# A change to a kernel

A Trainium2 kernel in raw Bass. Each change is traced through the code before it is run; then its result is given, and at the end why.

## The inputs

From the reference program:

~~~python
D_MODEL = 1024
BATCH = 1
SEQ = 512
DEPTH = 2
CONV_DIM = 512
CONV_WIDTH = 3
RET_HEADS = 4
RET_HEAD_DIM = 128
RET_DIM = RET_HEADS * RET_HEAD_DIM
GLA_HEADS = 4
GLA_KEY_HEAD_DIM = 64
GLA_VAL_HEAD_DIM = 128
GLA_KEY_DIM = GLA_HEADS * GLA_KEY_HEAD_DIM
GLA_VAL_DIM = GLA_HEADS * GLA_VAL_HEAD_DIM
GLA_GATE_RANK = 16
GLA_GATE_TAU = 16.0
N_BRANCHES = 3
CHUNK = 64
D_FF = (((8 * D_MODEL + 2) // 3 + 255) // 256) * 256
ROPE_BASE = 10000.0
EPS = 1e-6
IN_COLS = 3 * CONV_DIM + 4 * RET_DIM + 2 * GLA_KEY_DIM + 2 * GLA_VAL_DIM + GLA_GATE_RANK + N_BRANCHES * D_MODEL
DEPTH_2 = 1
HEAD_DIM = 64
D_MIX = D_MODEL
N_HEADS_A = (D_MIX // 2) // HEAD_DIM
N_KV_A = 2
N_HEADS_B = (D_MIX // 2) // HEAD_DIM
DILATED_CONFIGS = ((128, 1), (512, 4), (2048, 16))
Q_BLOCK = 128
GRID_W = 64
ROPE_THETA = 10000.0
D_FF_2 = 2816
NEG_INF = -1e30
A_Q = N_HEADS_A * HEAD_DIM
A_KV = N_KV_A * HEAD_DIM
B_QKV = N_HEADS_B * HEAD_DIM
QKV_COLS = A_Q + 2 * A_KV + 3 * B_QKV
def setup_inputs(seed=0):
    out = dict(first_inputs(seed))
    for name, value in second_inputs(seed + 1).items():
        if name != "x":
            out[name + "_2"] = value
    return out
def setup_inputs(seed=0):
    import zlib
    import numpy as np
    out = dict(_drawn_inputs(seed))
    spreads = {}
    factors = {'ffn1_pre_g_2': 7.795,
     'ffn1_post_g_2': 8.0,
     'mix_pre_g_2': 4.294,
     'mix_post_g_2': 21.3,
     'q_norm_g_2': 8.0,
     'k_norm_g_2': 8.0,
     'ffn2_pre_g_2': 36.863,
     'ffn2_post_g_2': 51.389}
    for name, (base, spread) in spreads.items():
        noise = np.random.default_rng([zlib.crc32(name.encode()), seed]).standard_normal(out[name].shape)
        drawn = base * np.exp(spread * noise) if base else spread * noise
        out[name] = __import__('jax').numpy.asarray(drawn.astype(out[name].dtype))
    for name, factor in factors.items():
        out[name] = (out[name] * factor).astype(out[name].dtype)
    return out
~~~

## The kernel

This version passes the check below. Parts that the changes do not touch are left out, as marked.

~~~python
import math
from contextlib import ExitStack
import numpy as np
import concourse.bass as bass
from concourse import mybir
F32 = mybir.dt.float32
F32R = mybir.dt.float32r
I32 = mybir.dt.int32
U32 = mybir.dt.uint32
ACT = mybir.ActivationFunctionType
ALU = mybir.AluOpType
AX = mybir.AxisListType
CONSTS = 16 * 4
EXP_LN = "natural_log_exp_and_others"
P = 128
T = 512
TT = T // P
D = 1024
KD = D // P
LAYERS = 2
EPS = 1e-6
CONV, RET, GKEY, GVAL, RANK = 512, 512, 256, 512, 16
HEADS = 4
DFF = 2816
FT = DFF // P
HD = 64
NEG = -1e30
LEVELS = (1, 128, 64, 32, 16, 8, 4, 2, 256, 512)
MASKED = LEVELS[1:8]
HALF = P // 2
Q_IN = 6
Q_S = 4
TH = T // 2
LAG = 2
# ... lines 35 to 41 stand in the diff
AHEAD = RING - 1
N_HEAD = 40
N_GATE = 12
# ... lines 45 to 61 left out
P_CONV, P_RETGN, P_GLAGN, P_BA, P_WGA = 32, 44, 48, 52, 54
N_PAR = P_WGA + KD * RANK
H_FIRST, H_F1POST, H_MPRE, H_MPOST, H_F2PRE, H_F2POST, H_QN, H_KN = 0, 8, 16, 24, 32, 40, 48, 49
# ... lines 65 to 72 stand in the diff
    def n(self, p):
        return self.quads * 4 + (self.s + p)
    def slot(self, p):
# ... lines 76 to 82 left out
class Outs:
    def __init__(self, quads, s=0):
        self.quads, self.s = quads, s
    def bank(self, e):
        return (self.s + e) % 4
    def uses(self, e):
        return self.quads + (self.s + e) // 4
# ... lines 90 to 92 left out
    def __init__(self, sem, per, credit=0):
        self.sem, self.per, self.credit = sem, per, credit
    def upto(self, inst, n):
        return inst * self.per + (self.credit + n)
class Use:
    def __init__(self, mem, drained, filled, n):
# ... lines 99 to 105 stand in the diff
        if h >= 1:
            layer += [(f"out{3 + h}", 7)]
        if h >= 2:
            layer += [(f"var{2 + h}", 6)]
    layer += [("out7", 7), ("var6", 6), ("var7", 6), ("post0a", 7), ("post0b", 7), ("pre1", 7), ("post1a", 7), ("post1b", 7)]
# ... lines 111 to 115 left out
    for key, b in layer:
        table[key] = (b, used[b])
# ... lines 118 to 120 left out
    for key, b in second:
        table[key] = (b, used[b])
        used[b] += 1
    return table, per
def build(nc, dram):
    ctx = ExitStack()
    with ctx:
        top = [(nc.sbuf_base + 127) // 128 * 128]
        def place(name, shape, dt=F32, offset=None):
            size = 4 * math.prod(shape[1:])
            if offset is None:
                offset = top[0]
                top[0] += (size + 31) // 32 * 32
                assert top[0] <= nc.sbuf_usable_end, name
            return nc.alloc_sbuf_tensor_at(name, shape, dt, offset=offset)
# ... lines 136 to 138 left out
        u_lo = place("u_lo", [P, KD, T], F32R)
        raw = place("raw", [P, RAW, BLK])
        w_hi = place("w_hi", [P, RING, BLK], F32R)
        w_lo = place("w_lo", [P, RING, BLK], F32R)
        sq_consts = place("sq_consts", [P, N_SQ, P])
        gla_masks = place("gla_masks", [P, len(MASKED), HALF])
        ret_cos = place("ret_cos", [P, T])
        ret_sin = place("ret_sin", [P, T])
        r = place("r", [P, T])
        r_tm = place("r_tm", [P, TT])
        acc = place("acc", [P, T])
        par_all = place("par_all", [P, LAYERS, N_PAR])
        par = place("par", [P, N_PAR])
        par2 = place("par2", [P, N_PAR2])
        inv_freq = place("inv_freq", [P, 1])
        wa2_all = place("wa2_all", [2 * RANK, LAYERS, GKEY])
        wa2 = place("wa2", [2 * RANK, GKEY])
        v_sum = place("v_sum", [P, TT, HEADS])
# ... lines 157 to 163 stand in the diff
        KB = 1024
        place("arena", [P, 88 * KB // 4])
        def region(name, shape, kb, dt=F32):
            assert kb * KB + 4 * math.prod(shape[1:]) <= 88 * KB, name
            return place(name, shape, dt, arena + int(kb * KB))
        sq_x = region("sq_x", [P, KD, T], 0)
        mix_out = region("mix_out", [P, KD, T], 0)
        ffn_out = place("ffn_out", [P, KD, T], F32, u_hi_at)
# ... lines 172 to 174 left out
        s_diag = region("s_diag", [P, HEADS, T], 16)
        s_off = region("s_off", [P, HEADS, 768], 24)
        g_v = region("g_v", [P, TT, GVAL], 36)
        ga_t = region("ga_t", [2 * RANK, T], 44)
        hn_r = region("hn_r", [P, 2, T], 44)
        g_cum = region("g_cum", [P, 2, T], 48)
# ... lines 181 to 188 stand in the diff
        c_b = region("c_b", [P, T], 79)
        z_b = region("z_b", [P, 2, T], 81)
        rot_in = region("rot_in", [P, 2, T], 48)
        rot_s = region("rot_s", [P, 2, T], 52)
        y_b = region("y_b", [P, HEADS, T], 48)
        y_c = region("y_c", [P, HEADS, T], 56)
        r_q = region("r_q", [P, HEADS, T], 64)
        r_k = region("r_k", [P, HEADS, T], 72)
        r_v = region("r_v", [P, TT, RET], 80)
        ret_mask = region("ret_mask", [P, HEADS, T], 36)
# ... lines 199 to 239 left out
        ps = [ctx.enter_context(nc.psum_tensor(f"bank{b}", [P, T], F32)) for b in range(8)]
# ... lines 241 to 259 left out
        drained = [sem(f"drained{b}") for b in range(8)]
        filled = [sem(f"filled{b}") for b in range(8)]
        def ev(name, per, credit=0):
            return Event(sem(name), per, credit)
# ... lines 264 to 268 left out
        r_done = ev("r_done", 3)
        out_sq = ev("out_sq", KD + 1)
        t_done = ev("t_done", 2 * (KD - 1))
        half_done = ev("half_done", 1)
# ... lines 273 to 289 stand in the diff
        y_hi = ev("y_hi", 12)
        y_lo = ev("y_lo", 12)
# ... lines 292 to 322 left out
        def side(key, li=None):
            b, n = side_table[key]
            return Use(ps[b], drained[b], filled[b], n if li is None else li * side_per[b] + n)
# ... lines 326 to 340 left out
        def pe_block(pe, bl, p, ou, e, in_hi, in_lo, k0=0, kn=KD, first=True, last=True, each_k=None):
# ... lines 342 to 345 left out
            for k in range(kn):
# ... lines 347 to 349 left out
                mm = three(ps[b][:, :], w_hi[:, s, w], w_lo[:, s, w], in_hi[:, k0 + k, :], in_lo[:, k0 + k, :],
# ... lines 351 to 379 left out
        def pe_sums_pre(pe, key, s, li=None):
# ... lines 381 to 384 left out
        def pe_sums_half(pe, key, s, hf, paired, li=None):
# ... lines 386 to 421 left out
        def pe_down_end(pe, bl, p, ou, e, key, s, li=None):
# ... lines 423 to 443 left out
        def pe_project_end(pe, bl, p, ou, e, in_hi, in_lo, key, s, li=None):
# ... lines 445 to 461 left out
        def pe_sums_tm(pe, key, li=None):
# ... lines 463 to 490 left out
        def act_rsqrt(act, key, li=None, half=False):
# ... lines 492 to 498 left out
        def act_rsqrt_half(act, key, hf, li=None, half=False):
# ... lines 500 to 543 left out
        def act_rsqrt_tm(act, key, li=None):
# ... lines 545 to 639 left out
        def pe_ffn(pe, s, f, bl, ou, pre, post, li=None, more=True):
# ... lines 641 to 664 left out
        def act_ffn(act, s, f, bl, ou, pre, post, li=None, half=False, next_gains=None):
# ... lines 666 to 690 left out
        def dve_ffn(dve, s, f, bl, ou, post_gains, next_gains=None):
            def up(j):
                b, o = turn(bl, ou, j, N_UP, N_UP)
                for i in range(2):
                    if not isinstance(j, int) or i > 0:
                        dve_split(dve, b, 2 * i + AHEAD)
                    else:
                        dve_split(dve, b, 1 + AHEAD)
                        dve.wait_ge(r_done.sem, r_done.upto(s, 1))
# ... lines 700 to 708 left out
                    dve.wait_ge(drained[o.bank(2 * i + 1)], o.uses(2 * i + 1) + 2)
# ... lines 710 to 717 left out
            for m in range(KD - 1):
                for q in range(3):
                    dve_split(dve, b1, 3 * m + q + AHEAD)
# ... lines 721 to 735 stand in the diff
            return slice(HD * (h % 2), HD * (h % 2) + HD)
        def tok(i, n=1):
            return slice(i * P, (i + n) * P)
# ... lines 739 to 746 left out
        def dilated_part(j):
            h, pair = j % 2, slice(j // 2 % 2 * 2, j // 2 % 2 * 2 + 2)
            of, lo, st = (d_q, d_q_lo, d_q_st) if j < 4 else (d_k, d_k_lo[h], d_k_st)
            rows = head_rows(h)
            return of[rows, pair, :], lo[rows, pair, :], st[h][rows, pair, :]
# ... lines 752 to 756 left out
        def _(sp):
# ... lines 758 to 760 left out
            def load(bl, p, col, size):
                if isinstance(col, int):
                    src = dram["weights"][:, col:col + size]
                else:
                    src = dram["weights"][:, bass.ds(sp.snap(col), size)]
# ... lines 766 to 778 left out
            with sp.Fori(0, LAYERS) as li:
                bl, col = Blocks(li * (N_LAYER // 4)), li * COLS_LAYER
                for i in range(N_HEAD):
                    load(bl, i, col + i * BLK, BLK)
                    if i == RV + 3:
                        src = side("out3", li)
                        sp.wait_ge(src.drained, src.n + 2)
                        sp.dma_start(ret_mask[:, :, :], dram["ret_mask"]).then_inc(masks_in, 16)
                with sp.Fori(0, GATE_TURNS) as j:
                    at = N_HEAD * BLK
                    for i in range(N_GATE):
                        size = BLK if i % 2 == 0 else BLK // 2
# ... lines 791 to 800 left out
            for i in range(N_QKV + KD):
# ... lines 802 to 805 left out
                if 12 <= i < 17:
# ... lines 807 to 809 left out
                    for h in range(2):
                        rows, other = head_rows(h), head_rows(1 - h)
                        sp.dma_start(st[h][other].bitcast(F32), (lo[h][rows] if j < 4 else st[h][rows]).bitcast(F32)).then_inc(dense_stacked, 16)
                if i == N_QKV + AHEAD + RAW - 1:
# ... lines 814 to 816 left out
                    for h in range(2):
                        rows, other = head_rows(h), head_rows(1 - h)
                        sp.dma_start(d_q_st[h][other].bitcast(F32), d_q_lo[rows, :, :].bitcast(F32)).then_inc(dilated_stacked, 16)
                        sp.dma_start(d_k_st[h][other].bitcast(F32), d_k_st[h][rows].bitcast(F32)).then_inc(dilated_stacked, 16)
            ffn(bl.on(N_QKV + KD), col + (N_QKV + KD) * BLK)
            for i in range(2 * KD):
                k, cols = K_ORDER[i % KD], token_half(i // KD)
                sp.wait_ge(x_ready.sem, x_ready.upto(7, i + 1))
                sp.dma_start(dram["out"][:, k, cols], x[:, k, cols]).then_inc(stored, 16)
            sp.wait_ge(stored, 16 * 2 * KD)
        @block.gpsimd
        def _(pool):
            credits = [(lo_split, RAW), (block_done, RING)] + [(d, 1) for d in drained]
            for i, (free, n) in enumerate(credits):
                nc.gpsimd.memset(wait_cell[:, i:i + 1], 0.0).then_inc(free, n)
            nc.gpsimd.memset(warm_r[:, :].bitcast(F32), 0.0).then_inc(warm_set, 1)
            for i in range(X_PARTS):
                pool.wait_ge(x_in[i], 16)
                c = len(credits) + i
                last = KD if i == X_PARTS - 1 else 0
# ... lines 837 to 851 stand in the diff
                    pool.wait_ge(rot_c.sem, rot_c.upto(li, i + 1))
                    nc.gpsimd.tensor_tensor(to, to, rot_s[:, i % 2, :], ALU.add).then_inc(rot_y.sem, 1)
# ... lines 854 to 856 left out
            for i in range(13):
                to, e, tab = rope_tile(i)
                if i < 5:
                    pool.wait_ge(q_n.sem, q_n.upto(0, i + 1))
                else:
                    pool.wait_ge(drained[ou.bank(e)], ou.uses(e) + 2)
                nc.gpsimd.tensor_tensor(to, q_in[:, i % Q_IN, :], rope_tab[:, tab, :], ALU.mult).then_inc(rope_c.sem, 1)
                pool.wait_ge(rope_z.sem, rope_z.upto(0, i + 1))
                pool.wait_ge(rope_c.sem, rope_c.upto(0, i + 1))
                nc.gpsimd.tensor_tensor(to, to, q_s[:, i % Q_S, :], ALU.add).then_inc(rope_y.sem, 1)
            pool.wait_ge(dense_stacked, 160)
            pool.wait_ge(rope_y.sem, 13)
            for h in range(2):
                nc.gpsimd.memset(d_k_lo[h][head_rows(1 - h), :, :].bitcast(F32), 0.0).then_inc(dilated_cleared, 1)
            for j in range(8):
                of, lo, st = dilated_part(j)
                pool.wait_ge(qk_hi.sem, 10 + j + 1)
# ... lines 874 to 909 stand in the diff
                def add(kt, qt, n, s, first=False, last=False):
                    return nc.tensor.matmul(use.mem[:, tok(qt, n)], g_v[:, kt, tok(h)], s, start=first, stop=last)
                for i in range(TT):
                    add(i, i, 1, s_diag[:, h, tok(i)], i == 0)
                add(0, 1, 1, s_off[:, h, 0:128])
                add(2, 3, 1, s_off[:, h, 128:256])
                add(0, 2, 2, s_off[:, h, 256:512])
                add(1, 2, 2, s_off[:, h, 512:768], last=True).then_inc(use.filled, 1)
            def ret_scores(h, li):
# ... lines 919 to 921 left out
                nc.tensor.matmul(use.mem[:, :], r_k[:, h, tok(0)], r_q[:, h, :], start=True, stop=True).then_inc(use.filled, 1)
                use = side(f"s{h}1", li)
                pe.wait_ge(use.drained, use.n + 1)
                nc.tensor.matmul(use.mem[:, 0:384], r_k[:, h, tok(1)], r_q[:, h, tok(1, 3)], start=True, stop=True)
                nc.tensor.matmul(use.mem[:, 384:512], r_k[:, h, tok(3)], r_q[:, h, tok(3)], start=True, stop=True).then_inc(use.filled, 1)
                use = side(f"s{h}2", li)
                pe.wait_ge(use.drained, use.n + 1)
                nc.tensor.matmul(use.mem[:, 0:256], r_k[:, h, tok(2)], r_q[:, h, tok(2, 2)], start=True, stop=True).then_inc(use.filled, 1)
            def ret_out(h, li):
                for i in range(3):
                    src = side(f"s{h}{i}", li)
# ... lines 933 to 938 left out
                for kt, a, b in ((0, 0, 512), (1, 512, 896), (2, 896, 1152), (3, 1152, 1280)):
                    mm = nc.tensor.matmul(use.mem[:, tok(kt, TT - kt)], r_v[:, kt, tok(h)], s[:, a:b], start=kt == 0, stop=kt == 3)
# ... lines 941 to 946 left out
            def layer(li):
# ... lines 948 to 959 left out
                for k in range(KD):
                    nc.tensor.matmul(use.mem[:, :], ga_w[:, k, :], u_hi[:, k, :], start=k == 0, stop=False)
                    mm = nc.tensor.matmul(use.mem[:, :], ga_w[:, k, :], u_lo[:, k, :], start=False, stop=k == KD - 1)
                mm.then_inc(use.filled, 1)
                pe_values(pe, bl, GV, ou, GV)
                src = side("ga", li)
                pe.wait_ge(src.drained, src.n + 2)
                pe.wait_ge(par_done.sem, par_done.upto(li, 2))
                for t in range(2):
# ... lines 969 to 983 stand in the diff
                        gla_out(i - 1, li)
                    if 2 <= i <= 5:
                        head_var(i - 2, li)
                pe_values(pe, bl, RV, ou, RV)
                for h in range(HEADS):
# ... lines 989 to 1082 left out
            def weigh(u):
# ... lines 1084 to 1089 left out
                src = side(f"pt{u}")
# ... lines 1091 to 1094 left out
                for j in range(TT):
                    mm = nc.tensor.matmul(use.mem[:, 0:HD], prob_t[:, u % 2, tok(j)], v[:, j, c:c + HD], start=j == 0, stop=j == TT - 1)
# ... lines 1097 to 1105 left out
            for k in range(KD):
                e = N_QKV + 64 + k
                if k == 0:
                    src = side("o62")
                    pe.wait_ge(src.drained, src.n + 2)
                    src = side("o63")
                    pe.wait_ge(src.drained, src.n + 2)
                pe.wait_ge(drained[ou.bank(e)], ou.uses(e) + 1)
                for t in range(TT):
                    mm = nc.tensor.transpose(ps[ou.bank(e)][:, tok(t)], heads[:, t, tok(k)], ident_c)
# ... lines 1116 to 1125 left out
        def _(act):
            def head_copy(n, li):
# ... lines 1128 to 1132 left out
                nc.scalar.activation(y, use.mem[:, :], ACT.Copy).then_inc(use.drained, 1)
                src = side(f"out{n}", li)
                act.wait_ge(src.drained, src.n + 2)
                nc.scalar.activation(sq_h[n % 2][:, :], y, ACT.Square).then_inc(hn_sq.sem, 1)
            def head_rsqrt(n, li):
                use = side(f"var{n}", li)
                act.wait_ge(use.filled, use.n + 1)
                if n >= 2:
                    act.wait_ge(hn_y.sem, hn_y.upto(li, n - 1))
                nc.scalar.activation(hn_r[:, n % 2, :], use.mem[:, :], ACT.Ln, scale=1.0 / P, bias=EPS).then_inc(use.drained, 1)
# ... lines 1143 to 1158 stand in the diff
                    act.wait_ge(block_done, bl.n(p + 3) + (RING + 1))
                    nc.scalar.activation(to[:, t, :], use.mem[:, :], ACT.Copy, scale=r_tm[:, t:t + 1]).then_inc(use.drained, 1)
            def gate_silu(g, ou, li):
                act.wait_ge(drained[ou.bank(GR + g)], ou.uses(GR + g) + 2)
                nc.scalar.activation(tgate[g % 2][:, :], tgate[g % 2][:, :], ACT.Silu).then_inc(silu_g.sem, 1)
            def y_high(n, li):
                if n < 4:
                    act.wait_ge(conv_y.sem, conv_y.upto(li, n + 1))
                    to, of = ya_hi, c_a[:, :]
                else:
                    act.wait_ge(y_gated.sem, y_gated.upto(li, n - 3))
                    to, of = (yc_hi, y_c[:, n % 4, :]) if n < 8 else (yb_hi, y_b[:, n % 4, :])
                nc.scalar.activation(to[:, n % 4, :], of, ACT.Copy).then_inc(y_hi.sem, 1)
            def rotate(i, ou, li):
                act.wait_ge(drained[ou.bank(RQ + i)], ou.uses(RQ + i) + 2)
                if i >= 2:
                    act.wait_ge(rot_y.sem, rot_y.upto(li, i - 1))
                for to, of in ((0, HALF), (HALF, 0)):
                    act.dma_start(rot_s[to:to + HALF, i % 2, :], rot_in[of:of + HALF, i % 2, :]).then_inc(rot_moved[i % 2], 16)
            def layer(li):
# ... lines 1179 to 1183 left out
                act.wait_ge(zeroed.sem, zeroed.upto(li, 4))
                nc.scalar.activation(ga_w[:, :, 0:RANK], par[:, P_WGA:].rearrange("p (k n) -> p k n", k=KD),
                                     ACT.Copy).then_inc(ga_split.sem, 1)
# ... lines 1187 to 1192 stand in the diff
                values(bl, GV, ou, GV, g_v)
                for t in range(2):
                    act.wait_ge(z_abs.sem, z_abs.upto(li, t + 1))
                    nc.scalar.activation(z_a[t][:, :], z_a[t][:, :], ACT.Exp).then_inc(z_exp.sem, 1)
                for t in range(2):
                    act.wait_ge(z_exp.sem, z_exp.upto(li, t + 1))
# ... lines 1199 to 1214 stand in the diff
                    if i <= 4:
                        head_copy(i - 1, li)
# ... lines 1217 to 1223 left out
                for h in range(HEADS):
# ... lines 1225 to 1303 left out
            for i in range(18):
# ... lines 1305 to 1321 left out
                if 2 <= i < 15:
# ... lines 1323 to 1330 left out
                    for q in range(4):
                        to, of = 32 * q, 32 * (q ^ 1)
                        act.dma_start(q_s[to:to + 32, j % Q_S, :], q_in[of:of + 32, j % Q_IN, :]).then_inc(rope_moved[j % Q_S], 16)
                if 6 <= i < 11:
                    of, _, st = dense_tile(i - 6)
                    act.wait_ge(rope_y.sem, i - 5)
                    for h in range(2):
                        rows = head_rows(h)
                        nc.scalar.activation(st[h][rows], of[rows], ACT.Copy).then_inc(qk_hi.sem, 1)
            values(bl, 14, ou, 14, d_v)
            for u in range(65):
                if 2 <= u < 18 and u % 2 == 0:
                    of, _, st = dilated_part(u // 2 - 1)
# ... lines 1344 to 1347 left out
                if u < 64:
                    e = N_QKV + u
                    act.wait_ge(maxed.sem, maxed.upto(0, u + 1))
                    if u >= 3:
                        old = side(f"pt{u - 3}")
                        act.wait_ge(old.filled, old.n + 1)
# ... lines 1354 to 1356 left out
                    nc.scalar.activation(prob[:, u % 3, :], ps[b][:, :], ACT.Exp, bias=row_max[:, u % 4:u % 4 + 1],
                                         accum_out=row_sum[:, u % 4:u % 4 + 1]).then_inc(drained[b], 1)
                if u >= 33:
# ... lines 1360 to 1362 left out
                    old = side(f"o{v - 2}")
                    act.wait_ge(old.filled, old.n + 1)
                    nc.scalar.activation(prob_t[:, v % 2, :], use.mem[:, :], ACT.Copy).then_inc(use.drained, 1)
            for k in range(KD):
                act.wait_ge(turned.sem, turned.upto(0, k + 1))
                nc.scalar.activation(u_hi[:, k, :], ps[ou.bank(N_QKV + 64 + k)][:, :], ACT.Copy).then_inc(hd_hi.sem, 1)
            for m in range(KD - 2):
                act_split(act, bl, N_QKV + m + AHEAD)
                act_out(act, 5, m, bl, N_QKV + m, ou, N_QKV + 64 + KD + m)
            act_join_mix(act, 5, bl, N_QKV, ou, N_QKV + 64 + KD, "post3", None, par2[:, H_F2PRE:H_F2PRE + KD])
# ... lines 1373 to 1421 stand in the diff
                nc.vector.tensor_tensor(lo[:, n % 4, :], of, hi[:, n % 4, :].bitcast(F32), ALU.subtract).then_inc(y_lo.sem, 1)
            def conv(i, bl, ou, li):
                c, part = i // 3, i % 3
# ... lines 1425 to 1451 stand in the diff
            def head_norm(n, li):
                y = (y_c if n < 4 else y_b)[:, n % 4, :]
                gain = (P_GLAGN if n < 4 else P_RETGN) + n % 4
                dve.wait_ge(hn_rr.sem, hn_rr.upto(li, n + 1))
                nc.vector.scalar_tensor_tensor(y, y, par[:, gain:gain + 1], hn_r[:, n % 2, :], ALU.mult, ALU.mult).then_inc(hn_y.sem, 1)
# ... lines 1457 to 1467 left out
            def ret_decay(h, li):
                s, mask = s_ret[:, h % 2, :], ret_mask[:, h, :]
                if h == 0:
                    dve.wait_ge(masks_in, li * 16 + 16)
                if h >= 2:
                    old = side(f"out{2 + h}", li)
# ... lines 1474 to 1484 left out
            def layer(li):
# ... lines 1486 to 1494 left out
                for i in range(4):
                    if i > 1:
                        split(i)
                    if i == 0:
                        split(1)
                        dve.wait_ge(r_done.sem, r_done.upto(s, 1))
                    use = result(ou, i)
                    dve.wait_ge(block_done, bl.n(i) + (RING + 1))
                    if i < 2:
                        nc.vector.scalar_tensor_tensor(g_q[:, i, :], use.mem[:, :], HD ** -0.5, r[:, :], ALU.mult, ALU.mult).then_inc(use.drained, 1)
                    else:
                        nc.vector.tensor_tensor(g_k[:, i - 2, :], use.mem[:, :], r[:, :], ALU.mult).then_inc(use.drained, 1)
# ... lines 1507 to 1512 left out
                for t in range(2):
                    use = side(f"z{t}", li)
                    dve.wait_ge(use.filled, use.n + 1)
                    nc.vector.tensor_scalar(z_b[:, t, :], use.mem[:, :], par[:, P_BA + t:P_BA + t + 1], None, ALU.add).then_inc(use.drained, 1)
                for t in range(2):
                    src = side(f"z{t}", li)
# ... lines 1519 to 1525 stand in the diff
                for t in range(2):
# ... lines 1527 to 1544 stand in the diff
                        y_low(3, li)
                    if i >= 2:
# ... lines 1547 to 1562 left out
                for t in range(TT):
                    dve.wait_ge(drained[ou.bank(RV + t)], ou.uses(RV + t) + 2)
                    nc.vector.tensor_reduce(v_sum[:, t, :], r_v[:, t, :].rearrange("p (h n) -> p h n", h=HEADS),
                                            AX.X, ALU.add).then_inc(rv_sum.sem, 1)
# ... lines 1567 to 1767 left out
    for li in range(LAYERS):
# ... lines 1769 to 1796 left out
    for li in range(LAYERS):
        cols = [per_partition(a["norm_mix_pre"][li + 1] if li + 1 < LAYERS else a["ffn1_pre_g_2"][0])]
# ... lines 1799 to 1802 left out
        out.append(np.concatenate(cols, axis=1))
    return np.stack(out, axis=1)
def second_gains(a):
    cols = [per_partition(a["norm_mix_pre"][0])]
    cols += [per_partition(a[n + "_2"][0]) for n in ("ffn1_post_g", "mix_pre_g", "mix_post_g", "ffn2_pre_g", "ffn2_post_g")]
    cols += [np.concatenate([a[n + "_2"][0][AXIAL]] * 2).reshape(P, 1) for n in ("q_norm_g", "k_norm_g")]
    return np.concatenate(cols, axis=1)
# ... lines 1810 to 1814 left out
    for lev in MASKED:
        mask = (i // lev == j // lev) & (j % lev < lev // 2)
# ... lines 1817 to 1838 left out
def kernel(**inputs):
# ... lines 1840 to 1853 left out
    dram = {k: nc.dram_tensor(f"in_{k}", v.shape, mybir.dt.from_np(v.dtype), kind="ExternalInput").ap() for k, v in arrays.items()}
    dram["out"] = nc.dram_tensor("out", (P, KD, T), F32, kind="ExternalOutput").ap()
# ... lines 1856 to 1859 left out
~~~

## The check

Each version is built for the chip and then run in the instruction-level simulator with its race detector on. The run must end, and the outputs must be finite and agree with the reference within bounds. A version can fail by a data race, a semaphore race, a deadlock, NaN or inf, wrong values, a read of memory that it has not written, or a refusal by the build. The simulator fills memory that was never written with NaN and refuses most reads of bytes that still belong to an earlier tile.

## Change 1, to the kernel above

~~~diff
--- before.py
+++ after.py
@@ -35,7 +35,7 @@
 K_ORDER = (6, 7, 0, 1, 2, 3, 4, 5)
 LATE_BANK = 5
 X_PARTS = 4
-UNITS = [(lev, t) for lev in LEVELS for t in range(2)]
+LAST = len(LEVELS) - 1
 BLK = 1024
 RING = 4
 RAW = 2
@@ -65,8 +65,8 @@
 N_PAR2 = 50
 C_ONES, C_IDENT, C_BD64 = range(3)
 N_SQ = 3
-def level_keys(u):
-    return [f"gla{u}{i}" for i in range(2 if UNITS[u][0] in (1, 512) else 1)]
+def level_keys(n):
+    return [f"gla{n}{i}" for i in range(HEADS if n in (0, LAST) else 2)]
 class Blocks:
     def __init__(self, quads, s=0):
         self.quads, self.s = quads, s
@@ -99,7 +99,7 @@
         self.mem, self.drained, self.filled, self.n = mem, drained, filled, n
 def side_banks():
     layer = [("pre0", 7), ("tm0", 6), ("ga", 4), ("z0", 5), ("z1", 6)]
-    layer += [(key, 4 + i % 4) for i, key in enumerate(k for u in range(len(UNITS)) for k in level_keys(u))]
+    layer += [(key, 4 + i % 4) for i, key in enumerate(k for n in range(len(LEVELS)) for k in level_keys(n))]
     layer += [("out0", 7), ("out1", 7), ("out2", 7), ("var0", 6), ("out3", 7), ("var1", 6), ("var2", 6), ("var3", 6)]
     for h in range(HEADS):
         layer += [(f"s{h}0", 4), (f"s{h}1", 5), (f"s{h}2", 6)]
@@ -157,7 +157,7 @@
         row_max = place("row_max", [P, 4])
         row_sum = place("row_sum", [P, 4])
         row_inv = place("row_inv", [P, 4])
-        wait_cell = place("wait_cell", [P, 2 * len(UNITS)])
+        wait_cell = place("wait_cell", [P, 40])
         scratch_at = top[0]
         S = [place(f"scratch{i}", [P, T]) for i in range(5)]
         arena = top[0]
@@ -181,8 +181,9 @@
         g_q = region("g_q", [P, 2, T], 52)
         g_k = region("g_k", [P, 2, T], 56)
         lev_e = region("lev_e", [P, 2, T], 60)
-        lev_q = region("lev_q", [P, 2, T], 64)
-        lev_k = region("lev_k", [P, 2, T], 68)
+        lev_q = [region("lev_q0", [P, 2, T], 64), region("lev_q1", [P, 2, T], 44)]
+        lev_k = [region("lev_k0", [P, 2, T], 68), region("lev_k1", [P, 2, T], 81)]
+        r_r = region("r_r", [P, T], 86)
         c_t = region("c_t", [P, T], 72)
         c_z = region("c_z", [P, T + 2], 74)
         c_a = region("c_a", [P, T], 77)
@@ -273,17 +274,17 @@
         late_out = ev("late_out", 1)
         r_tm_done = ev("r_tm_done", 1)
         par_done = ev("par_done", 2)
-        zeroed = ev("zeroed", 4)
+        zeroed = ev("zeroed", 5)
         ga_split = ev("ga_split", 2)
         z_abs = ev("z_abs", 2)
         z_exp = ev("z_exp", 2)
         z_ln = ev("z_ln", 2)
         z_log = ev("z_log", 2)
         cum_done = ev("cum_done", 2)
-        n_lev = len(UNITS) - 2
-        lev_d = ev("lev_d", n_lev)
-        lev_x = ev("lev_x", n_lev)
-        lev_qk = ev("lev_qk", n_lev)
+        lev_d = ev("lev_d", LAST)
+        lev_x = ev("lev_x", LAST)
+        lev_qk = ev("lev_qk", LAST)
+        r_squared = ev("r_squared", 1)
         conv_t = ev("conv_t", 4)
         conv_a = ev("conv_a", 12)
         conv_y = ev("conv_y", 4)
@@ -721,15 +722,16 @@
                 dve_out(dve, s, m, o1, m, post_gains, ffn_out)
             dve_join_ffn(dve, s, f, b1, o1, post_gains, ffn_out, next_gains)
         GQ, GK, GV, CV, RQ, RK, RV, GR, RG = 0, 2, 4, 8, 20, 24, 28, 32, 36
-        unit_no = {u: i for i, u in enumerate(UNITS)}
-        def conv_units(i):
-            return [2 + 2 * (i - 3), 3 + 2 * (i - 3)] if 3 <= i <= 11 else []
+        def both(ap):
+            return ap[:, :, :].rearrange("p t n -> p (t n)")
+        def conv_level(i):
+            return i - 2 if 3 <= i <= 11 else 0
         def halves(ap, lev):
             v = ap.rearrange("p (n b) -> p n b", b=lev)
             return v[:, :, 0:lev // 2], v[:, :, lev // 2:lev]
         def middles(ap, lev):
             v, h = ap.rearrange("p (n b) -> p n b", b=lev), lev // 2
-            return v[:, :, h - 1:h].to_broadcast([P, T // lev, h])
+            return v[:, :, h - 1:h].to_broadcast([P, 2 * T // lev, h])
         def by_head(ap):
             return ap[:, 0:T].rearrange("p (h n) -> p h n", h=2)
         def head_rows(h):
@@ -837,15 +839,19 @@
                 nc.gpsimd.memset(wait_cell[:, c:c + 1], 0.0).then_inc(x_ready.sem, KD // X_PARTS + last)
             with pool.Fori(0, LAYERS) as li:
                 nc.gpsimd.memset(ga_w[:, :, :].bitcast(F32), 0.0).then_inc(zeroed.sem, 1)
-                nc.gpsimd.memset(lev_q[:, :, :], 0.0).then_inc(zeroed.sem, 1)
-                nc.gpsimd.memset(lev_k[:, :, :], 0.0).then_inc(zeroed.sem, 1)
+                nc.gpsimd.memset(lev_q[0][:, :, :], 0.0).then_inc(zeroed.sem, 1)
+                nc.gpsimd.memset(lev_k[0][:, :, :], 0.0).then_inc(zeroed.sem, 1)
                 nc.gpsimd.memset(c_z[:, 0:2], 0.0).then_inc(zeroed.sem, 1)
+                old = side("z1", li)
+                pool.wait_ge(old.filled, old.n + 1)
+                nc.gpsimd.memset(lev_q[1][:, :, :], 0.0).then_inc(zeroed.sem, 1)
                 ou = layer_outs(li)
                 for i in range(8):
                     to = (r_q if i < 4 else r_k)[:, i % 4, :]
                     if i == 0:
-                        old = side(f"gla{len(UNITS) - 1}1", li)
-                        pool.wait_ge(old.filled, old.n + 1)
+                        for h in (2, 3):
+                            old = side(f"gla{LAST}{h}", li)
+                            pool.wait_ge(old.filled, old.n + 1)
                     pool.wait_ge(drained[ou.bank(RQ + i)], ou.uses(RQ + i) + 2)
                     nc.gpsimd.tensor_tensor(to, rot_in[:, i % 2, :], ret_cos[:, :], ALU.mult).then_inc(rot_c.sem, 1)
                     pool.wait_ge(rot_z.sem, rot_z.upto(li, i + 1))
@@ -874,36 +880,46 @@
                 nc.gpsimd.tensor_tensor(lo, of, st.bitcast(F32), ALU.subtract).then_inc(dilated_lo.sem, 1)
         @block.tensor
         def _(pe):
-            def unit(u, li):
-                lev, t = UNITS[u]
-                if lev == 1:
+            def level(n, li):
+                if n == 0:
                     for e in range(4):
                         pe.wait_ge(drained[layer_outs(li).bank(GQ + e)], layer_outs(li).uses(GQ + e) + 2)
-                    q, k = g_q[:, t, :], g_k[:, t, :]
                 else:
-                    pe.wait_ge(lev_qk.sem, lev_qk.upto(li, u - 1))
-                    q, k = lev_q[:, u % 2, :], lev_k[:, u % 2, :]
-                for i, key in enumerate(level_keys(u)):
-                    use = side(key, li)
-                    pe.wait_ge(use.drained, use.n + 1)
-                    if lev == 1:
+                    pe.wait_ge(lev_qk.sem, lev_qk.upto(li, n))
+                q, k = lev_q[(n - 1) % 2], lev_k[(n - 1) % 2]
+                use = [side(key, li) for key in level_keys(n)]
+                if n == LAST:
+                    for t in range(2):
+                        for h in range(2):
+                            pe.wait_ge(use[2 * t + h].drained, use[2 * t + h].n + 1)
+                        for kt in range(2):
+                            for h in range(2):
+                                mm = nc.tensor.matmul(use[2 * t + h].mem[:, kt * TH:kt * TH + TH], k[head_rows(h), t, tok(kt)],
+                                                      q[head_rows(h), t, 0:TH], start=True, stop=True)
+                                if kt == 1:
+                                    mm.then_inc(use[2 * t + h].filled, 1)
+                    return
+                for i, bank in enumerate(use):
+                    pe.wait_ge(bank.drained, bank.n + 1)
+                    if n == 0:
+                        t, rows = i // 2, head_rows(i)
                         for kt in range(TT):
-                            mm = nc.tensor.matmul(use.mem[:, tok(kt)], k[head_rows(i), tok(kt)], q[head_rows(i), tok(kt)],
+                            mm = nc.tensor.matmul(bank.mem[:, tok(kt)], g_k[rows, t, tok(kt)], g_q[rows, t, tok(kt)],
                                                   start=True, stop=True)
                     else:
-                        tiles = [i] if lev == 512 else [0, 2] if lev == 256 else range(TT)
-                        n = T // 2 // len(tiles)
+                        tiles = [0, 2] if LEVELS[n] == 256 else range(TT)
+                        size = T // 2 // len(tiles)
                         for c, kt in enumerate(tiles):
-                            cols = slice(c * n, (c + 1) * n)
-                            mm = nc.tensor.matmul(by_head(use.mem)[:, :, cols], k[:, tok(kt)], by_head(q)[:, :, cols],
+                            cols = slice(c * size, (c + 1) * size)
+                            mm = nc.tensor.matmul(by_head(bank.mem)[:, :, cols], k[:, i, tok(kt)], by_head(q[:, i, :])[:, :, cols],
                                                   start=True, stop=True)
-                    mm.then_inc(use.filled, 1)
+                    mm.then_inc(bank.filled, 1)
             def gla_out(h, li):
                 if h % 2 == 0:
                     for t in range(TT):
                         pe.wait_ge(drained[layer_outs(li).bank(GV + t)], layer_outs(li).uses(GV + t) + 2)
                     for hh in range(2):
-                        src = side(f"gla{unit_no[(512, h // 2)]}{hh}", li)
+                        src = side(f"gla{LAST}{h + hh}", li)
                         pe.wait_ge(src.drained, src.n + 2)
                 use = side(f"out{h}", li)
                 pe.wait_ge(use.drained, use.n + 1)
@@ -969,15 +985,13 @@
                     use = side(f"z{t}", li)
                     pe.wait_ge(use.drained, use.n + 1)
                     nc.tensor.matmul(use.mem[:, :], wa2[:, tok(t)], ga_t[:, :], start=True, stop=True).then_inc(use.filled, 1)
-                unit(0, li)
-                unit(1, li)
+                level(0, li)
                 for i in range(12):
                     project(CV + i)
-                    for u in conv_units(i - 1):
-                        unit(u, li)
+                    if conv_level(i - 1):
+                        level(conv_level(i - 1), li)
                 project(RQ)
-                for u in conv_units(11):
-                    unit(u, li)
+                level(LAST, li)
                 for i in range(1, 8):
                     project(RQ + i)
                     if i <= 4:
@@ -1143,16 +1157,23 @@
                 src = side(f"var{n}", li)
                 act.wait_ge(src.drained, src.n + 2)
                 nc.scalar.activation(hn_r[:, n % 2, :], hn_r[:, n % 2, :], ACT.Exp, scale=-0.5).then_inc(hn_rr.sem, 1)
-            def level_exp(u, li):
-                act.wait_ge(lev_d.sem, lev_d.upto(li, u - 1))
-                nc.scalar.activation(lev_e[:, u % 2, :], lev_e[:, u % 2, :], ACT.Exp, scale=1.0 / 16).then_inc(lev_x.sem, 1)
-            def take_off(u, li):
-                lev, t = UNITS[u]
-                for i, key in enumerate(level_keys(u)):
+            def level_exp(n, li):
+                act.wait_ge(lev_d.sem, lev_d.upto(li, n))
+                nc.scalar.activation(both(lev_e), both(lev_e), ACT.Exp, scale=1.0 / 16).then_inc(lev_x.sem, 1)
+            def take_off(n, li):
+                for i, key in enumerate(level_keys(n)):
                     use = side(key, li)
                     act.wait_ge(use.filled, use.n + 1)
-                    a = 0 if lev == 256 else 256 * (i + 1)
-                    nc.scalar.activation(s_off[:, 2 * t:2 * t + 2, a:a + T // 2], by_head(use.mem), ACT.Copy).then_inc(use.drained, 1)
+                    if n == LAST:
+                        nc.scalar.activation(s_off[:, i, TH:3 * TH], use.mem[:, :], ACT.Copy).then_inc(use.drained, 1)
+                    else:
+                        nc.scalar.activation(s_off[:, 2 * i:2 * i + 2, 0:TH], by_head(use.mem), ACT.Copy).then_inc(use.drained, 1)
+            def first_tap(i, ou, li):
+                c = i // 3
+                act.wait_ge(drained[ou.bank(CV + i)], ou.uses(CV + i) + 2)
+                if c > 0:
+                    act.wait_ge(y_lo.sem, y_lo.upto(li, c))
+                nc.scalar.activation(c_a[:, :], c_z[:, 0:T], ACT.Copy, scale=par[:, P_CONV + c:P_CONV + c + 1]).then_inc(conv_a.sem, 1)
             def values(bl, p, ou, e, to):
                 for t in range(TT):
                     use = result(ou, e + t)
@@ -1187,6 +1208,8 @@
                 split(1)
                 act_rsqrt(act, "pre0", li)
                 act_rsqrt_tm(act, "tm0", li)
+                act.wait_ge(r_done.sem, r_done.upto(s, 1))
+                nc.scalar.activation(r_r[:, :], r[:, :], ACT.Square).then_inc(r_squared.sem, 1)
                 for i in range(2, 8):
                     split(i)
                 act.wait_ge(r_tm_done.sem, r_tm_done.upto(li, 1))
@@ -1199,16 +1222,16 @@
                     nc.scalar.activation(z_a[t][:, :], z_a[t][:, :], ACT.Ln, bias=1.0).then_inc(z_ln.sem, 1)
                 for i in range(12):
                     split(CV + i)
-                    for u in conv_units(i):
-                        level_exp(u, li)
+                    if i % 3 == 1:
+                        first_tap(i, ou, li)
+                    if conv_level(i + 1):
+                        level_exp(conv_level(i + 1), li)
                     if i == 11:
-                        take_off(16, li)
-                        take_off(17, li)
+                        take_off(LAST - 1, li)
                     if i % 3 == 2:
                         y_high(i // 3, li)
                 split(RQ)
-                take_off(18, li)
-                take_off(19, li)
+                take_off(LAST, li)
                 for i in range(1, 8):
                     split(RQ + i)
                     rotate(i - 1, ou, li)
@@ -1373,49 +1396,51 @@
             act_ffn(act, 6, 3, bl.on(N_QKV + KD), ou.on(N_QKV + 64 + 2 * KD), "pre4", "post4", half=True)
         @block.vector
         def _(dve):
-            def exponents(u, li):
-                lev, t = UNITS[u]
-                cl, cr = halves(g_cum[:, t, :], lev)
-                mid = middles(g_cum[:, t, :], lev)
-                el, er = halves(lev_e[:, u % 2, :], lev)
-                if t == 0:
+            def exponents(n, li):
+                lev = LEVELS[n]
+                cl, cr = halves(both(g_cum), lev)
+                mid = middles(both(g_cum), lev)
+                el, er = halves(both(lev_e), lev)
+                if n == 1:
                     dve.wait_ge(cum_done.sem, cum_done.upto(li, 2))
-                if u >= 4:
-                    dve.wait_ge(lev_qk.sem, lev_qk.upto(li, u - 3))
+                else:
+                    dve.wait_ge(lev_qk.sem, lev_qk.upto(li, n - 1))
                 nc.vector.tensor_tensor(er, cr, mid, ALU.subtract)
                 nc.vector.tensor_tensor(el, mid, cl, ALU.subtract).then_inc(lev_d.sem, 1)
-            def decayed(u, li):
-                lev, t = UNITS[u]
-                el, er = halves(lev_e[:, u % 2, :], lev)
-                dve.wait_ge(lev_x.sem, lev_x.upto(li, u - 1))
-                if u >= 4:
-                    for key in level_keys(u - 2):
+            def decayed(n, li):
+                lev, q, k = LEVELS[n], lev_q[(n - 1) % 2], lev_k[(n - 1) % 2]
+                dve.wait_ge(lev_x.sem, lev_x.upto(li, n))
+                if n > 2:
+                    for key in level_keys(n - 2):
                         old = side(key, li)
                         dve.wait_ge(old.filled, old.n + 1)
-                for h in range(2):
-                    to = by_head(lev_q[:, u % 2, :])[head_rows(h), h, :].rearrange("p (n b) -> p n b", b=lev // 2)
-                    nc.vector.tensor_tensor(to, halves(g_q[:, t, :], lev)[1][head_rows(h)], er[head_rows(h)], ALU.mult)
-                nc.vector.tensor_tensor(halves(lev_k[:, u % 2, :], lev)[0], halves(g_k[:, t, :], lev)[0], el, ALU.mult).then_inc(lev_qk.sem, 1)
-            def select(u, li):
-                lev, t = UNITS[u]
-                if lev == 1:
-                    for h, key in enumerate(level_keys(u)):
-                        use = side(key, li)
-                        dve.wait_ge(use.filled, use.n + 1)
-                        tiles = [ap.rearrange("p (a n) -> p a n", a=TT) for ap in (s_diag[:, 2 * t + h, :], use.mem[:, :])]
+                def right(ap):
+                    return ap.rearrange("p t (n b) -> p t n b", b=lev)[:, :, :, lev // 2:]
+                if n == LAST:
+                    nc.vector.tensor_tensor(q[:, :, 0:TH], g_q[:, :, TH:T], lev_e[:, :, TH:T], ALU.mult)
+                else:
+                    for h in range(2):
+                        rows = head_rows(h)
+                        to = q[rows, :, h * TH:h * TH + TH].rearrange("p t (n b) -> p t n b", b=lev // 2)
+                        nc.vector.tensor_tensor(to, right(g_q[rows, :, :]), right(lev_e[rows, :, :]), ALU.mult)
+                nc.vector.tensor_tensor(halves(both(k), lev)[0], halves(both(g_k), lev)[0],
+                                        halves(both(lev_e), lev)[0], ALU.mult).then_inc(lev_qk.sem, 1)
+            def select(n, li):
+                lev = LEVELS[n]
+                for i, key in enumerate(level_keys(n)):
+                    use = side(key, li)
+                    dve.wait_ge(use.filled, use.n + 1)
+                    if n == 0:
+                        tiles = [ap.rearrange("p (a n) -> p a n", a=TT) for ap in (s_diag[:, i, :], use.mem[:, :])]
                         diagonal = ident_c.rearrange("p (o n) -> p o n", o=1).to_broadcast([P, TT, P])
                         nc.vector.tensor_tensor(tiles[0], tiles[1], diagonal, ALU.mult).then_inc(use.drained, 1)
-                elif lev in MASKED:
-                    use = side(f"gla{u}0", li)
-                    dve.wait_ge(use.filled, use.n + 1)
-                    n, b = P // lev, lev // 2
-                    mask = gla_masks[:, MASKED.index(lev), :].rearrange("p (o n b) -> p o n b", o=1, b=b).to_broadcast([P, TT, n, b])
-                    nc.vector.memset(wait_cell[:, u:u + 1], 0.0)
-                    for h in range(2):
-                        to = s_diag[:, 2 * t + h, :].rearrange("p (a n b) -> p a n b", a=TT, b=lev)[:, :, :, b:]
-                        of = by_head(use.mem)[:, h, :].rearrange("p (a n b) -> p a n b", a=TT, b=b)
-                        copy = nc.vector.copy_predicated(to, mask.bitcast(U32), of)
-                    copy.then_inc(use.drained, 1)
+                    else:
+                        b = lev // 2
+                        mask = gla_masks[:, MASKED.index(lev), :].rearrange("p (o n b) -> p o n b", o=1, b=b).to_broadcast([P, 2 * TT, P // lev, b])
+                        nc.vector.memset(wait_cell[:, 2 * n + i:2 * n + i + 1], 0.0)
+                        to = s_diag[:, 2 * i:2 * i + 2, :].rearrange("p h (a n b) -> p (h a) n b", a=TT, b=lev)[:, :, :, b:]
+                        of = use.mem[:, :].rearrange("p (a n b) -> p a n b", a=2 * TT, b=b)
+                        nc.vector.copy_predicated(to, mask.bitcast(U32), of).then_inc(use.drained, 1)
             def y_low(n, li):
                 dve.wait_ge(y_hi.sem, y_hi.upto(li, n + 1))
                 hi, lo, of = ((ya_hi, ya_lo, c_a[:, :]), (yc_hi, yc_lo, y_c[:, n % 4, :]), (yb_hi, yb_lo, y_b[:, n % 4, :]))[n // 4]
@@ -1425,27 +1450,25 @@
                 use = result(ou, CV + i)
                 dve.wait_ge(block_done, bl.n(CV + i) + (RING + 1))
                 if part == 0:
-                    nc.vector.tensor_tensor(c_t[:, :], use.mem[:, :], r[:, :], ALU.mult).then_inc(use.drained, 1)
-                    dve.wait_ge(drained[ou.bank(CV + i)], ou.uses(CV + i) + 2)
-                    nc.vector.tensor_tensor(c_t[:, :], c_t[:, :], r[:, :], ALU.mult).then_inc(conv_t.sem, 1)
+                    if c == 0:
+                        dve.wait_ge(r_squared.sem, r_squared.upto(li, 1))
+                    nc.vector.tensor_tensor(c_t[:, :], use.mem[:, :], r_r[:, :], ALU.mult).then_inc(use.drained, 1)
                 elif part == 1:
-                    dve.wait_ge(conv_t.sem, conv_t.upto(li, c + 1))
-                    nc.vector.tensor_tensor(c_z[:, 2:], use.mem[:, :], c_t[:, :], ALU.mult).then_inc(use.drained, 1)
-                    dve.wait_ge(drained[ou.bank(CV + i)], ou.uses(CV + i) + 2)
+                    dve.wait_ge(drained[ou.bank(CV + i - 1)], ou.uses(CV + i - 1) + 2)
                     if c == 0:
                         dve.wait_ge(zeroed.sem, zeroed.upto(li, 4))
-                    for w in range(3):
-                        gain = par[:, P_CONV + 4 * w + c:P_CONV + 4 * w + c + 1]
-                        if w == 0:
-                            nc.vector.tensor_scalar(c_a[:, :], c_z[:, 0:T], gain, None, ALU.mult).then_inc(conv_a.sem, 1)
-                        else:
-                            dve.wait_ge(conv_a.sem, conv_a.upto(li, 3 * c + w))
-                            nc.vector.scalar_tensor_tensor(c_a[:, :], c_z[:, w:w + T], gain, c_a[:, :], ALU.mult, ALU.add).then_inc(conv_a.sem, 1)
+                    nc.vector.tensor_tensor(c_z[:, 2:], use.mem[:, :], c_t[:, :], ALU.mult).then_inc(use.drained, 1)
                 else:
                     nc.vector.tensor_tensor(c_b[:, :], use.mem[:, :], r[:, :], ALU.mult).then_inc(use.drained, 1)
                     dve.wait_ge(drained[ou.bank(CV + i)], ou.uses(CV + i) + 2)
                     dve.wait_ge(conv_a.sem, conv_a.upto(li, 3 * c + 3))
                     nc.vector.tensor_tensor(c_a[:, :], c_a[:, :], c_b[:, :], ALU.mult).then_inc(conv_y.sem, 1)
+            def next_taps(i, li):
+                c = i // 3
+                for w in (1, 2):
+                    gain = par[:, P_CONV + 4 * w + c:P_CONV + 4 * w + c + 1]
+                    dve.wait_ge(conv_a.sem, conv_a.upto(li, 3 * c + w))
+                    nc.vector.scalar_tensor_tensor(c_a[:, :], c_z[:, w:w + T], gain, c_a[:, :], ALU.mult, ALU.add).then_inc(conv_a.sem, 1)
             def rotated(i, li):
                 dve.wait_ge(rot_moved[i % 2], li * 128 + (i // 2 * 32 + 32))
                 nc.vector.tensor_tensor(rot_s[:, i % 2, :], rot_s[:, i % 2, :], ret_sin[:, :], ALU.mult).then_inc(rot_z.sem, 1)
@@ -1519,7 +1542,6 @@
                     dve.wait_ge(src.drained, src.n + 2)
                     nc.vector.scalar_tensor_tensor(z_a[t][:, :], z_b[:, t, :], -1.0, z_b[:, t, :], ALU.mult, ALU.min).then_inc(z_abs.sem, 1)
                 select(0, li)
-                select(1, li)
                 for t in range(2):
                     dve.wait_ge(z_ln.sem, z_ln.upto(li, t + 1))
                     nc.vector.scalar_tensor_tensor(z_b[:, t, :], z_b[:, t, :], 0.0, z_a[t][:, :], ALU.min, ALU.subtract).then_inc(z_log.sem, 1)
@@ -1527,18 +1549,20 @@
                     dve.wait_ge(z_log.sem, z_log.upto(li, t + 1))
                     nc.vector.tensor_tensor_scan(g_cum[:, t, :], ones_c[:, 0:1].to_broadcast([P, T]), z_b[:, t, :], 0.0,
                                                  ALU.mult, ALU.add).then_inc(cum_done.sem, 1)
-                dve.wait_ge(zeroed.sem, zeroed.upto(li, 4))
+                dve.wait_ge(zeroed.sem, zeroed.upto(li, 5))
                 for i in range(12):
-                    for u in conv_units(i):
-                        exponents(u, li)
                     split(CV + i)
                     if i % 3 == 0 and i > 0:
                         y_low(i // 3 - 1, li)
                     conv(i, bl, ou, li)
-                    for u in conv_units(i):
-                        decayed(u, li)
-                    for u in conv_units(i - 1):
-                        select(u, li)
+                    if conv_level(i):
+                        decayed(conv_level(i), li)
+                    if i % 3 == 1:
+                        next_taps(i, li)
+                    if conv_level(i + 1):
+                        exponents(conv_level(i + 1), li)
+                    if 0 < conv_level(i - 1) < LAST - 1:
+                        select(conv_level(i - 1), li)
                 for i in range(8):
                     split(RQ + i)
                     if i == 0:
~~~

### Trace

1. The diff in order.
- `UNITS` becomes `LAST = 9`. `level_keys(n)` gives 4 keys for n=0 and n=9, otherwise 2.
- `side_banks` enumerates those keys over banks 4 to 7.
- `wait_cell` stays 40 wide.
- `lev_q` and `lev_k` become pairs at 64/44 and 68/81 KB. `r_r` is new at 86 KB.
- `zeroed` has 5 increments per layer, `lev_d`/`lev_x`/`lev_qk` have 9, and `r_squared` is new.
- `both`, `conv_level` and `middles` are the changed helpers.
- Pool gets a fifth memset, and its r_q wait moves to gla92 and gla93.
- PE `unit` becomes `level`. ACT gains the `r` Square and `first_tap`, and has wider `level_exp` and `take_off`.
- DVE has wider `exponents`, `decayed` and `select`, a changed `conv`, and `next_taps`.

2. Keys and banks. The count is 4 + 8*2 + 4 = 24. Level 0 takes banks 4,5,6,7. Odd levels 1 to 7 take 4,5 and even levels 2 to 8 take 6,7. Level 9 takes 4,5,6,7. Each key is drained once: level 0 and levels 1 to 7 by `select`, 8 and 9 by `take_off`. In DVE, `0 < conv_level(i - 1) < LAST - 1` runs i=4..10, giving levels 1..7. The counts agree.

3. Memory. `lev_q1` covers 44-48, over `ga_t` (44-46) and `hn_r` (44-48). `lev_k1` covers 81-85, exactly `z_b`. `r_r` covers 86-88, ending at the 88 KB assert bound. `c_b` is 79-81. Later `r_v` takes 80-88.

4. Does the memset of `lev_q1` hit `ga_t` while PE reads it? Pool waits for `side("z1")` filled. Both z matmuls read `ga_t` and z1 is the later; the Trainium skill's TensorE page says matmuls complete in program order. The `hn_r` of the previous layer ended long before this z1. In this layer ACT writes `hn_r` only after `take_off(8)` and `take_off(9)`, so PE has finished reading `lev_q1`. Closed.

5. `lev_k[1]` has no memset. Does level 2 read unwritten bytes? `decayed(2)` writes the left 32 of each 64, while PE reads all of `k[:, i, tok(kt)]`. The right halves hold `z_b`, written in full for t=0,1 as finite log-sigmoids. Those rows of the product have j%64 >= 32, and the mask `(j % lev < lev // 2)` drops them in `copy_predicated`. Levels 4 and 6 find older finite keys or z_b there, also masked. Level 8 (256) reads tiles 0 and 2 only, exactly the written left halves. Level 9 uses `k0` tiles 0,1, columns 0-255, written. The scan's reads of `z_b` are covered by `cum_done` before `exponents(1)`. Finite and unused, so it closes.

6. `lev_q` zeros. Levels 1..8 write head h rows into columns h*256..; the other rows must remain zero. q0 and q1 are both memset, and DVE waits `zeroed.upto(li, 5)` ahead of the loop. Level 9 overwrites q0 columns 0-255 in all rows, but contracts only `head_rows(h)`, so no zero is needed. Its h=0 and h=1 row tiles go to distinct banks, so no two row tiles share a bank.

7. Does `zeroed` deadlock? ACT waits for li*5+4. The fifth increment needs z1, which comes after ACT's `ga_w`. The first four do not need z1. No cycle.

8. Level pipeline. DVE i=2: `exponents(1)` on 1024 columns; ACT i=2: `level_exp(1)`; DVE i=3: `decayed(1)`, then `exponents(2)`, which waits lev_qk 1. PE i=4: project, then `level(1)`; DVE i=4: `select(1)`. DVE i=5: `decayed(3)` waits gla10 and gla11 filled, so q0/k0 are free. Last: ACT i=10 `level_exp(9)`, DVE i=11 `decayed(9)` after gla7 filled, PE `level(9)` after `project(RQ)`. `level(8)` comes at PE i=11, and ACT i=11 drains it. Each wait points to an earlier position.

9. Conv. In part 0, `c_t = psum * r_r`; part 1 waits for drained of CV+i-1, which covers `c_t`. `c_z` is multiplied, ACT `first_tap` waits drained of CV+i, and `next_taps` waits conv_a 3c+1 and 3c+2. At i=4 ACT waits y_lo 1, posted by DVE's `y_low(0)` at i=3 after y_hi 1 from ACT i=2. ACT then waits lev_d 3, which DVE posts after `next_taps(4)`; that needs only `first_tap(4)`, already issued. No cycle. Can two engines' increments of `conv_a` meet one wait? ACT's next one follows y_lo c, which follows the wait at 3c for the previous channel. They are serial.

10. Is `c_z` free when rewritten at i=4? ACT's read ended before conv_a 1, DVE's before conv_a 3, both awaited. The `c_z[:, 0:2]` zeros are covered for ACT by its earlier zeroed wait of 4.

11. `r_r`: ACT waits r_done before Square; DVE waits r_squared at c=0. `r_v` overwrites it only after ACT passes conv_y 4, which follows conv(9). The definition of `s` in the ACT layer is in omitted lines and decides nothing here.

12. Shapes. For lev=2, `to` is [64,2,256,1] and `right(...)` matches; that is three free dimensions, within the three-dimensional tensor-tensor patterns the Trainium skill's VectorE scalar-operand page names, if partitions are counted apart, as its SBUF page does. Inputs start at the same partition. In `select`, (h a) merges: stride 512 for h and 128 for a, four of which make 512; PSUM order h, tile, 64 columns gives 8 groups. Mask [P,8,n,b] matches. `wait_cell` index peaks at 15.

13. Outputs. `take_off(8)` fills `s_off` 0:256 for heads 2i,2i+1; `take_off(9)` fills 256:768 for head i, kt 0 then 1, as `gla_out` reads them. Does `gla_out(0)` see `s_diag` and level 8? Level 9's waits on banks 4-7 include the drains by `select(7)` and `take_off(8)`. Pool's `r_q` waits gla92 and gla93, the last PE reads of q0/k0.

14. Weighing. No printed line yields a fault. The riskiest new access is PE reading `z_b` leftovers inside `lev_k1`; the predicate mask closes it for levels 2, 4 and 6, and tile selection closes it for level 8. The remaining risk lies in omitted lines and pattern limits. The forecast is a pass.

Verdict before the run: it passes the check (chance of passing: 80 in 100).

### Result

The version read memory that it had not written, or went out of bounds.

~~~text
RuntimeError: Attempt to read data for sbuf tensor lev_k1_97 (id: 54) accessed memory that's potentially conflicting with
  - z_b_103 (line 135, 
~~~

## Trying a fix

The message refuses a read through `lev_k1_97` (id 54) because bytes may still belong to `z_b_103`. Line 135 is printed beside `z_b_103`, and the text is cut after it. The change's `region("lev_k1", [P, 2, T], 81)` covers exactly the 81 to 85 KB of `z_b`. Level 2 has lev 64, so `decayed(2)` writes only the first 32 columns of each 64, yet `level(2)` reads whole tiles `k[:, i, tok(kt)]`. The other halves were last written as `z_b`; masking the products later does not make that read legal. `lev_q[1]` and `lev_k[0]` have memsets, `lev_k[1]` has none. A repair must write all of `lev_k[1]` after the scans read `z_b` and before `decayed(2)`. Moving the tensor would still leave its right halves unwritten.

~~~diff
--- before.py
+++ after.py
@@ -275,5 +275,5 @@
         r_tm_done = ev("r_tm_done", 1)
         par_done = ev("par_done", 2)
-        zeroed = ev("zeroed", 5)
+        zeroed = ev("zeroed", 6)
         ga_split = ev("ga_split", 2)
         z_abs = ev("z_abs", 2)
@@ -846,4 +846,6 @@
                 pool.wait_ge(old.filled, old.n + 1)
                 nc.gpsimd.memset(lev_q[1][:, :, :], 0.0).then_inc(zeroed.sem, 1)
+                pool.wait_ge(cum_done.sem, cum_done.upto(li, 2))
+                nc.gpsimd.memset(lev_k[1][:, :, :], 0.0).then_inc(zeroed.sem, 1)
                 ou = layer_outs(li)
                 for i in range(8):
@@ -1550,5 +1552,5 @@
                     nc.vector.tensor_tensor_scan(g_cum[:, t, :], ones_c[:, 0:1].to_broadcast([P, T]), z_b[:, t, :], 0.0,
                                                  ALU.mult, ALU.add).then_inc(cum_done.sem, 1)
-                dve.wait_ge(zeroed.sem, zeroed.upto(li, 5))
+                dve.wait_ge(zeroed.sem, zeroed.upto(li, 6))
                 for i in range(12):
                     split(CV + i)
~~~

Waiting for both `cum_done` increments puts the memset after the last `z_b` read, and the DVE wait for six puts it before `decayed(2)`. Every byte that PE reads then belongs to `lev_k1`. The scans precede the DVE wait and need no later Pool work, so no cycle forms; the waits for four keep their meaning, and no space is added. The remaining risk is a fault hidden behind the first one, in overlaps or left-out lines. Chance of passing: 84 in 100.

The patched version passed the check.

The pass confirms that clearing `lev_k[1]` under its own name cures the fault for the check; the patched version was not run on a chip. Given up is overlap: VectorE waits before the whole convolution loop for a memset that only `decayed(2)` needs, and Pool waits for both scans before it. By the code, the patch only quiets the check: it replaces values that no result uses. The try's "must write all of `lev_k[1]`" says too much: only the halves that `decayed(2)` leaves alone lack a write, and a copy placed over no other tensor would not have to wait for the scans. The memset and the raised counts were tested together.

## Why change 1 failed

The rule comes from the stated check: for most reads, a matmul operand's here among them, a byte must have been last written under the name through which it is read, whatever becomes of the product afterwards. Before the change, one `lev_k` at 68 KB served each level after the first, and Pool cleared it whole in each layer, so the halves that `decayed` leaves alone already held zeros or an earlier level's keys, written under that name.

By the code, a chip's values would likely survive without the memset: stale finite keys only produce rows that the mask `j % lev < lev // 2` excludes from `copy_predicated`, and level 8 reads written tiles only. This is not run.

On a chip. Only the checker objects to this; by the code and the pages no harm to the result on a chip follows (not run).

The trace in hindsight. The forecast was wrong at step 5. It asked the right question and then closed with "Finite and unused, so it closes". That tests whether the values matter, not whether the read is allowed by the check.

The printed lines sufficed: two regions at 81 KB, a memset for each level buffer but one, a half write at level 2 and a full-tile matmul operand. Step 14 repeated the error by calling this the riskiest access and letting the predicate mask close it.

Step 5's reading of level 8 holds: the left halves of 256 are tiles 0 and 2. So does its remark that `cum_done` covers the scans' reads of `z_b`, on which the patched version rests. Its masking argument holds too, but bears on the chip's values only.

To carry over. When a buffer gains a second copy, whether or not it lies over another tensor, check that every byte read through the new name was last written under it; a mask applied to the product later does not excuse the read in this checker.
